# A change to a kernel

A Trainium2 kernel in raw Bass. Each change is traced through the code before it is run; then its result is given, and at the end why.

## The inputs

From the reference program:

~~~python
D_MODEL = 1024
BATCH = 1
SEQ = 512
DEPTH = 1
D_MIX = D_MODEL
D_LRU = D_MIX // 2
D_CONV = D_MIX - D_LRU
LRU_HEADS = 8
LRU_HEAD_DIM = D_LRU // LRU_HEADS
LRU_CONV_WIDTH = 4
LRU_C = 8.0
LRU_A_MIN = 0.9
LRU_A_MAX = 0.999
CONV_GROUPS = 8
CONV_GROUP_DIM = D_CONV // CONV_GROUPS
CONF_KERNEL = 31
PEER_HEADS = 8
PEER_N_KEYS = 128
PEER_N_EXPERTS = PEER_N_KEYS ** 2
PEER_D_QUERY = 256
PEER_HALF = PEER_D_QUERY // 2
PEER_TOPK = 16
PEER_BLOCK = 128
EPS = 1e-6
DEPTH_2 = 2
N_A_LAYERS = DEPTH_2 // 2
N_B_LAYERS = DEPTH_2 - N_A_LAYERS
MEM_TOKENS = 256
D_FF = 2816
HEAD_DIM = 64
MEM_HEADS = 4
MEM_WIDTH = MEM_HEADS * HEAD_DIM
MLSTM_HEADS = 4
MLSTM_HEAD_DIM = 192
MLSTM_WIDTH = MLSTM_HEADS * MLSTM_HEAD_DIM
MLSTM_CHUNK = 128
CONV_WIDTH = 4
DILATED_GROUPS = ((128, 1), (512, 4), (2048, 16))
HEADS_PER_GROUP = 4
N_DIL_HEADS = HEADS_PER_GROUP * len(DILATED_GROUPS)
DIL_WIDTH = N_DIL_HEADS * HEAD_DIM
A_IN_WIDTH = 4 * MLSTM_WIDTH + 2 * MLSTM_HEADS + MEM_WIDTH
def setup_inputs(seed=0):
    out = dict(first_inputs(seed))
    for name, value in second_inputs(seed + 1).items():
        if name != "x":
            out[name + "_2"] = value
    return out
def setup_inputs(seed=0):
    import zlib
    import numpy as np
    out = dict(_drawn_inputs(seed))
    spreads = {}
    factors = {'lru_b_rg': 6.167,
     'lru_b_ig': 5.49,
     'beta_lru': 3.066,
     'beta_conv': 2.846,
     'ffn1_norm_2': 4.884,
     'ffn2_norm_2': 5.554,
     'mix_norm_2': 4.38,
     'mem_norm_2': 8.0,
     'mem_q_norm_2': 8.0,
     'mem_k_norm_2': 8.0,
     'a_h_norm_2': 5.69,
     'b_q_norm_2': 8.0,
     'kv_norm_2': 8.0,
     'kv_k_norm_2': 8.0,
     'rel_bias_2': 3.005}
    for name, (base, spread) in spreads.items():
        noise = np.random.default_rng([zlib.crc32(name.encode()), seed]).standard_normal(out[name].shape)
        drawn = base * np.exp(spread * noise) if base else spread * noise
        out[name] = __import__('jax').numpy.asarray(drawn.astype(out[name].dtype))
    for name, factor in factors.items():
        out[name] = (out[name] * factor).astype(out[name].dtype)
    return out
~~~

## The kernel

This version passes the check below. Parts that the changes do not touch are left out, as marked.

~~~python
from contextlib import ExitStack
import concourse.bass as bass
import numpy as np
from concourse import mybir
FP = mybir.dt.float32
FR = mybir.dt.float32r
BF = mybir.dt.bfloat16
U32 = mybir.dt.uint32
ALU = mybir.AluOpType
ACT = mybir.ActivationFunctionType
AX = mybir.AxisListType.X
P = 128
T = 512
D = 1024
DC = D // P
TT = T // P
# ... lines 17 to 21 left out
HEADS, KEYS, TOPK = 8, 128, 16
HP = 2 * HEADS
EXPERT_GROUP = 8
EXPERT_GROUPS = KEYS // EXPERT_GROUP
FF = 2816
FC = FF // P
MEM_T, MEM_HEADS, HD = 256, 4, 64
# ... lines 29 to 34 left out
DIL_HEADS, DIL_PER_GROUP = 12, 4
DIL_W = DIL_HEADS * HD
DILATIONS = ((128, 1), (512, 4), (2048, 16))
BUCKETS, MAX_DISTANCE = 32, 2048
ML_PIECES = [[(0, 0, 128), (1, 0, 64)], [(1, 64, 64), (2, 0, 128)],
             [(3, 0, 128), (4, 0, 64)], [(4, 64, 64), (5, 0, 128)]]
# ... lines 41 to 46 stand in the diff
    for name, n in (("mix_g", 8), ("ffn_g", 8), ("final_g", 8), ("ffn1_g", 16), ("ffn2_g", 16),
                    ("mix2_g", 16), ("mem_g", 16), ("kv_g", 8), ("lru_w", 16), ("lru_b", 4),
                    ("b_rg", 8), ("b_ig", 8), ("lam", 8), ("conf_w", 124), ("conf_b", 4),
# ... lines 50 to 52 left out
        VEC[name] = at
        at += n
    return at
# ... lines 56 to 59 left out
class Machine:
    def __init__(self, nc, ctx):
        self.nc, self.ctx = nc, ctx
        self.x = self.tensor("residual", DC, T)
        self.n_hi = self.tensor("normed_high", DC, T, dt=FR)
        self.n_lo = self.tensor("normed_low", DC, T, dt=FR)
        self.ring = self.tensor("weight_ring", SLOTS, PANEL)
        self.w_hi = self.tensor("weight_high", PARTS, PANEL, dt=FR)
        self.w_lo = self.tensor("weight_low", PARTS, PANEL, dt=FR)
        self.sum = self.tensor("residual_squares", T)
# ... lines 70 to 72 left out
        self.banks = ctx.enter_context(nc.psum_tensor("banks", [P, 8, T], FP))
        self.bank = [self.banks[:, b, :] for b in range(8)]
        self.reached = {}
        self.sems = {}
        self.loaded = [self.sem(f"panel_loaded{s}") for s in range(SLOTS)]
# ... lines 78 to 83 stand in the diff
        self.spaces = 0
        self.eps = EPS
        self.hidden = self.sem("hidden_ready")
        self.vector_order = Order(self.sem("vector_order"))
        self.scalar_order = Order(self.sem("scalar_order"))
    def tensor(self, name, *dims, dt=FP, ctx=None):
        return (ctx or self.ctx).enter_context(self.nc.sbuf_tensor(name, [P, *dims], dt))
    def sem(self, name):
        if name not in self.sems:
            self.sems[name] = self.ctx.enter_context(self.nc.semaphore(name))
            self.reached[name] = 0
        return self.sems[name]
    def v(self, name, column=0):
        at = VEC[name] + column
# ... lines 98 to 100 left out
        self.m, self.floats, self.at = m, floats, 0
# ... lines 102 to 118 left out
        self.space, self.at = space, at
    def cut(self, at, *dims):
        return self.space.cut(self.at + at, *dims)
class Count:
    def __init__(self, m, name, total):
        self.sem, self.base = m.sem(name), m.reached[name] if name in m.reached else 0
        m.reached[name] = self.base + total
class Order:
    def __init__(self, sem):
        self.sem, self.n = sem, 0
    def step(self, eng, ins):
        ins.then_inc(self.sem, 1)
        self.n += 1
        eng.wait_ge(self.sem, self.n)
def low_count(p):
    return p + 1 + SLOTS
def used_count(p):
    return p + 1 + PARTS
def panel(dram, j, width=None, column=0):
    return dram[bass.ds(j, 1), :, column:column + (width or PANEL)].rearrange("o p n -> p (o n)")
def load_panel(m, sp, p, s, source, width=PANEL):
    sp.wait_ge(m.low, low_count(p - SLOTS))
    sp.dma_start(m.ring[:, s, 0:width], source).then_inc(m.loaded[s], 16)
# ... lines 142 to 149 stand in the diff
    else:
        split_high(m, act, (turn + 1, 0), 0, width)
def split_low(m, pool, n, widths=(PANEL,)):
    first = m.panels
    body = len(widths) * SLOTS if len(widths) > 1 else SLOTS
# ... lines 155 to 170 stand in the diff
def n_lo(m, tokens=slice(0, T)):
    return lambda c: m.n_lo[:, c, tokens]
def weight_panels(m, sp, dram, n, ahead):
    if n > SLOTS:
        with sp.Fori(1, n // SLOTS) as i:
            for s in range(SLOTS):
                load_panel(m, sp, i * SLOTS + (m.panels + s), s, panel(dram, i * SLOTS + s))
    for s, (source, width) in enumerate(ahead):
        load_panel(m, sp, m.panels + n + s, s, source, width)
def panel_products(m, pe, n, tokens=slice(0, T)):
    first, fill0 = m.panels, m.fills // SLOTS
# ... lines 182 to 190 stand in the diff
    sq = m.sum if c == 0 else m.square[:, c % 2, :]
    m.vector_order.step(dve, m.nc.vector.tensor_tensor(sq[:, :] if c == 0 else sq, x, x, ALU.mult))
    if c:
        m.vector_order.step(dve, m.nc.vector.tensor_tensor(m.sum[:, :], m.sum[:, :], sq, ALU.add))
def start(m, io, ahead):
# ... lines 196 to 198 left out
    with nc.Block() as block:
        @block.sync
        def _(sp):
            sp.dma_start(m.const[:, :], io["constants"]).then_inc(loaded, 16)
            sp.dma_start(m.vec[:, :], io["vectors"]).then_inc(loaded, 16)
# ... lines 204 to 209 stand in the diff
        @block.vector
        def _(dve):
            for c in range(DC):
                if c % 2 == 0:
                    dve.wait_ge(x_loaded[c // 2], 16)
                add_squares(m, dve, c)
# ... lines 216 to 221 stand in the diff
        @block.scalar
        def _(act):
            split_high(m, act, (0, 0), 0)
def rms(m, src, dst, gain, chunks, width, scratch=None, residual=False):
    nc = m.nc
    sums = 1 if residual else chunks
    squared = Count(m, "norm_squared", 0 if residual else chunks)
    summed = Count(m, "norm_summed", sums)
    rooted = Count(m, "norm_rooted", 1)
    scaled = Count(m, "norm_scaled", chunks)
    high = Count(m, "norm_high", chunks)
    total = m.bank[7]
    with ExitStack() as ctx:
# ... lines 235 to 237 left out
        with nc.Block() as block:
            @block.scalar
            def _(act):
# ... lines 241 to 245 left out
                nc.scalar.activation(root, total[:, 0:width], ACT.Sqrt, bias=m.eps,
                                     scale=1.0 / (chunks * P)).then_inc(rooted.sem, 1)
                if not callable(dst):
                    input_high(m, act, chunks, lambda c: out[:, c, :], dst, scaled, high)
                elif residual:
                    for c in range(chunks):
                        act.wait_ge(scaled.sem, scaled.base + c + 1)
                        nc.scalar.activation(out[:, c, :], src(c), ACT.Square).then_inc(high.sem, 1)
            @block.tensor
            def _(pe):
# ... lines 256 to 258 left out
                for c in range(0 if residual else chunks):
                    pe.wait_ge(squared.sem, squared.base + c + 1)
                    nc.tensor.matmul(total[:, 0:width], m.const[:, ONES:ONES + P], sq[:, c % 4, :],
                                     start=(c == 0), stop=(c == chunks - 1)).then_inc(summed.sem, 1)
# ... lines 263 to 267 left out
            def _(dve):
# ... lines 269 to 276 left out
                elif residual:
                    dve.wait_ge(high.sem, high.base + 2)
                    m.vector_order.step(dve, nc.vector.tensor_tensor(m.sum[:, :], out[:, 0, :], out[:, 1, :], ALU.add))
                    for c in range(2, chunks):
                        dve.wait_ge(high.sem, high.base + c + 1)
# ... lines 282 to 284 left out
def input_high(m, act, chunks, value, dst, scaled, high):
    for c in range(chunks):
        act.wait_ge(scaled.sem, scaled.base + c + 1)
        m.nc.scalar.activation(m.n_hi[:, dst + c, :], value(c), ACT.Copy).then_inc(high.sem, 1)
def input_low(m, eng, ops, chunks, value, dst, high):
    for c in chunks:
        eng.wait_ge(high.sem, high.base + c + 1)
# ... lines 292 to 294 left out
def linear_add(m, dram, ahead):
    nc = m.nc
    first, turn0 = m.panels, m.panels // SLOTS
    with nc.Block() as block:
# ... lines 299 to 312 left out
        def _(dve):
            for c in range(DC):
                dve.wait_ge(m.used, used_count(first + c))
                m.vector_order.step(dve, nc.vector.tensor_tensor(m.x[:, c, :], m.x[:, c, :], m.bank[c % 4][:, :], ALU.add))
                dve.sem_inc(m.bank_free[c % 4], 1)
# ... lines 318 to 327 left out
def hybrid_branches(m, io, space, ahead):
# ... lines 329 to 348 left out
    first = m.panels
# ... lines 350 to 362 left out
    with nc.Block() as block:
# ... lines 364 to 396 left out
        def _(act):
# ... lines 398 to 402 left out
            for j in range(4 * C4):
# ... lines 404 to 406 left out
                act.wait_ge(m.used, used_count(first + j))
# ... lines 408 to 542 left out
GATHERED = 128
DENSE = T - GATHERED
COPIES = P // GATHERED
PICKS = HEADS * TOPK // COPIES
DENSE_TOKENS = slice(GATHERED, T)
ROUTE_PANELS = 56
SPREAD_PANELS = 24
LATE_PANELS = 16
PARKED = (ROUTE_PANELS + SPREAD_PANELS + LATE_PANELS) // EXPERT_GROUP
ROWS = 4
SPREAD_T = 64
GATE_PARTS = 3
def panels_ahead(dram, at=0, widths=(PANEL,) * SLOTS):
# ... lines 556 to 563 left out
def route(m, io, found):
    nc = m.nc
    first = m.panels
    u_first = first + HP
    U = ROUTE_PANELS
# ... lines 569 to 575 left out
    with ExitStack() as ctx:
# ... lines 577 to 590 left out
        part = take(2, HEADS * TOPK).bitcast(U32)
        partf = take(2, HEADS * TOPK)
        buffers = take(SLOTS, DENSE)
        with nc.Block() as block:
# ... lines 595 to 627 left out
            def _(act):
                for j in range(HP):
                    split_next(m, act, first // SLOTS + j // SLOTS, j % SLOTS)
                    act.wait_ge(m.used, used_count(first + j))
                    m.scalar_order.step(act, nc.scalar.activation(q[:, j, :], m.bank[j % 4][:, :], ACT.Copy))
                    act.sem_inc(m.bank_free[j % 4], 1)
                    act.sem_inc(q_ready, 1)
                for k in range(4 * TT):
                    act.wait_ge(s_done, k + 1)
                    nc.scalar.activation(s[:, 4 * k:4 * k + 4, :].rearrange("p a b -> p (a b)"),
                                         m.bank[4 + k % 4][:, :], ACT.Copy).then_inc(s_evac, 1)
# ... lines 639 to 696 left out
def spread_gates(m, io, found, picked):
    nc = m.nc
    first, turn0, fill0 = m.panels, m.panels // SLOTS, m.fills // SLOTS
    U0 = ROUTE_PANELS
    U = SPREAD_PANELS
# ... lines 702 to 709 left out
    done = m.sem("spread_products")
# ... lines 711 to 713 left out
    gated = m.sem("spread_softmax")
# ... lines 715 to 719 left out
    with ExitStack() as ctx:
# ... lines 721 to 736 left out
        def tokens(row, at):
            return row[:, bass.ds(at, PAIR * BATCH)].rearrange("p (b t) -> p b t", b=PAIR).unsqueeze(2)\
                .to_broadcast([P, PAIR, KEYS, BATCH])
        with nc.Block() as block:
            @block.vector
            def _(dve):
# ... lines 743 to 746 left out
                nc.vector.tensor_tensor(e, e, total.unsqueeze(3).to_broadcast([P, TT, HEADS, TOPK]), ALU.mult)\
                  .then_inc(gated, 1)
# ... lines 749 to 754 left out
                dve.wait_ge(gated, 1)
# ... lines 756 to 760 left out
                dve.sem_inc(done, 2 * PAIR)
                dve.wait_ge(turned, 1)
                value = m.bank[6][:, GATHERED:T]
                for k in range(GATE_PARTS):
                    m.vector_order.step(dve, nc.vector.tensor_copy(gate16[:, k, :], value))
                    if k < GATE_PARTS - 1:
                        m.vector_order.step(dve, nc.vector.tensor_tensor(rest[:, k, :], value, gate16[:, k, :],
                                                                         ALU.subtract))
                        value = rest[:, k, :]
                dve.sem_inc(gt_ready, 1)
# ... lines 771 to 773 left out
                with dve.Fori(0, DENSE // BATCH // PAIR // 2) as i:
                    for h in range(2):
                        t0 = i * (2 * PAIR * BATCH) + h * PAIR * BATCH
                        dve.wait_ge(done, i * (2 * PAIR) + (h + 1) * PAIR)
# ... lines 778 to 787 left out
            def _(pool):
                for h in range(2):
                    pool.sem_inc(gate_stored[h], 16)
                split_low(m, pool, U)
            @block.tensor
            def _(pe):
                pe.sem_inc(evac, BATCHES)
                pe.wait_ge(gated, 1)
# ... lines 796 to 798 left out
                                                  found[:, t, w * P:(w + 1) * P], m.const[:, IDENT:IDENT + P])
                ins.then_inc(turned, 1)
# ... lines 801 to 809 stand in the diff
                            h, place = b // PAIR, b % PAIR
                            if place == 0:
# ... lines 812 to 821 left out
                            ins.then_inc(done, 1)
            @block.scalar
            def _(act):
# ... lines 825 to 830 left out
                def turn(i, r):
                    act.wait_ge(gate_stored[r], i * 16 + 16)
                    for s in range(SLOTS):
                        activate(m, act, buffers, i * 2 + (turn0 + r), s, turn0 - U0 // SLOTS, activated, stored)
                        for b in range(BATCHES):
                            k = s * BATCHES + b
                            act.wait_ge(done, i * (2 * SLOTS * BATCHES) + (r * SLOTS * BATCHES + k + 2 * PAIR + 1))
                            out = stage[r][:, :, k * BATCH:(k + 1) * BATCH]
                            nc.scalar.activation(out.rearrange("p a t -> p t a"),
                                                 m.bank[4 + b][:, :].rearrange("p (t a) -> p t a", t=BATCH),
                                                 ACT.Copy).then_inc(evac, 1)
# ... lines 842 to 847 left out
            def _(sp):
                def turn(i, r):
# ... lines 850 to 863 left out
                if TURNS % 2:
                    turn(TURNS // 2, 0)
                for s in range(SLOTS):
                    sp.wait_ge(stored[s], 16 + 16 * (U0 + U) // SLOTS)
                for r in range(2):
                    sp.wait_ge(gate_stored[r], 16 + 16 * ((TURNS + 1 - r) // 2))
    m.panels += U
    m.fills += U
LATE_STEPS = LATE_PANELS
PARKED_STEPS = PARKED * EXPERT_GROUP
EXPERT_GROUPS_LEFT = EXPERT_GROUPS - PARKED
# ... lines 875 to 883 stand in the diff
        self.expert = m.tensor("picked_experts", PICKS, dt=U32, ctx=ctx)
        self.gate = m.tensor("picked_gates", PICKS, ctx=ctx)
    def open_rows(self, m, ctx):
        self.rows = m.tensor("picked_rows", ROWS, 2 * D, ctx=ctx)
        self.hidden = m.tensor("picked_hidden", PICKS, ctx=ctx)
        self.active = m.tensor("picked_active", PICKS, ctx=ctx)
        self.weight = m.tensor("picked_weight", PICKS, ctx=ctx)
        self.fold = m.tensor("picked_fold", GATHERED, ctx=ctx)
        self.loaded = [m.sem(f"picked_loaded{r}") for r in range(ROWS)]
# ... lines 893 to 902 left out
def fetch_rows(m, pool, io, picked, step):
    for k in range(PICKS):
        if FETCH_AT[k] == step:
            if k >= ROWS:
                pool.wait_ge(picked.added, k - ROWS + 1)
            m.nc.gpsimd.indirect_dma_start(
                picked.rows[:, k % ROWS, :], None, io["expert_rows"],
                bass.IndirectOffsetOnAxis(ap=picked.expert[:, k:k + 1], axis=0)).then_inc(picked.loaded[k % ROWS], 16)
def use_rows(m, dve, picked, step):
    for k in range(PICKS):
        halves = picked.rows[:, k % ROWS, :].rearrange("p (w a n) -> p w a n", w=2, a=2)
        if DOT_AT[k] == step:
            dve.wait_ge(picked.loaded[k % ROWS], 16 * (k // ROWS + 1))
            m.nc.vector.scalar_tensor_tensor(out=halves[:, 0], in0=halves[:, 0], scalar=1.0, in1=picked.token,
                                             op0=ALU.mult, op1=ALU.mult, accum_out=picked.hidden[:, k:k + 1])\
                .then_inc(picked.dotted, 1)
        if ADD_AT[k] == step:
            dve.wait_ge(picked.weighed, k + 1)
            dve.wait_ge(picked.added, k)
            m.nc.vector.scalar_tensor_tensor(out=picked.total, in0=halves[:, 1], scalar=picked.weight[:, k:k + 1],
                                             in1=picked.total, op0=ALU.mult, op1=ALU.add).then_inc(picked.added, 1)
def weigh_rows(m, act, picked, step):
    for k in range(PICKS):
        if DOT_AT[k] + 1 == step:
            act.wait_ge(picked.dotted, k + 1)
            m.nc.scalar.activation(picked.active[:, k:k + 1], picked.hidden[:, k:k + 1], ACT.Gelu_apprx_tanh)\
                .then_inc(picked.activated, 1)
# ... lines 930 to 940 stand in the diff
    U = LATE_PANELS
    U0 = ROUTE_PANELS + SPREAD_PANELS
    u_first, u_turn = m.panels, (m.panels - U0) // SLOTS
    first, turn0, fill0 = m.panels + U, (m.panels + U) // SLOTS, (m.fills + U) // SLOTS
# ... lines 945 to 951 stand in the diff
    with ExitStack() as ctx:
        space = Space(m, ctx, "parked", 2 * E * DENSE + (2 + SLOTS) * DENSE)
        gates = space.take(DENSE // SPREAD_T, E * SPREAD_T)
        value = space.take(E, DENSE)
        tmp = space.take(2, DENSE)
        buffers = space.take(SLOTS, DENSE)
        hi = [m.tensor(f"parked_high{h}", E, DENSE, dt=FR, ctx=ctx) for h in range(2)]
        lo = [m.tensor(f"parked_low{h}", E, DENSE, dt=FR, ctx=ctx) for h in range(2)]
        by_token = gates.rearrange("p n (j t) -> p n j t", j=E)
        doubled = picked.rows[:, ROWS - 1, 0:D].rearrange("p (c k t) -> p c k t", c=DC, k=COPIES)
        def gate(dve, g, h, c):
            nc.vector.tensor_tensor(tmp[:, c % 2, :].rearrange("p (n t) -> p n t", t=SPREAD_T),
                                    value[:, c, :].rearrange("p (n t) -> p n t", t=SPREAD_T),
                                    by_token[:, :, c, :], ALU.mult).then_inc(product, 1)
            dve.wait_ge(product, g * E + (c + 1))
            nc.vector.tensor_copy(hi[h][:, c, :], tmp[:, c % 2, :]).then_inc(high, 1)
            dve.wait_ge(high, g * E + (c + 1))
            nc.vector.tensor_tensor(lo[h][:, c, :], tmp[:, c % 2, :], hi[h][:, c, :].bitcast(FP), ALU.subtract)\
              .then_inc(gated, 1)
# ... lines 971 to 999 stand in the diff
                for k in range(U):
                    activate(m, act, buffers, (u_first + k) // SLOTS, k % SLOTS, u_turn, activated, stored)
                    weigh_rows(m, act, picked, k)
                for k in range(N):
                    split_next(m, act, turn0 + k // SLOTS, k % SLOTS)
                    weigh_rows(m, act, picked, U + k)
            @block.tensor
            def _(pe):
                pe.wait_ge(picked.doubled, 1)
                for c in range(DC):
                    ins = nc.tensor.transpose(m.bank[4 + c // 4][:, c % 4 * P:(c % 4 + 1) * P],
                                              doubled[:, c].rearrange("p k t -> p (k t)"), m.const[:, IDENT:IDENT + P])
# ... lines 1012 to 1024 stand in the diff
            @block.vector
            def _(dve):
                def add(g, c):
                    dve.wait_ge(m.used, g * E + used_count(first + c))
                    x = m.x[:, c, DENSE_TOKENS]
                    nc.vector.tensor_tensor(x, x, m.bank[c % SLOTS][:, 0:DENSE], ALU.add)\
                      .then_inc(m.bank_free[c % SLOTS], 1)
                own = lambda part: part[:, :, 0:GATHERED].bitcast(FP).unsqueeze(2).to_broadcast([P, DC, COPIES, GATHERED])
                nc.vector.tensor_tensor(doubled, own(m.n_hi), own(m.n_lo), ALU.add).then_inc(picked.doubled, 1)
                ident = m.const[:, IDENT:IDENT + P]
                m.vector_order.step(dve, nc.vector.tensor_copy(picked.fold[:, :], ident[:, 0:GATHERED]))
                for k in range(1, COPIES):
                    m.vector_order.step(dve, nc.vector.tensor_tensor(
# ... lines 1038 to 1057 stand in the diff
    nc = m.nc
    E = EXPERT_GROUP
    GROUPS = EXPERT_GROUPS_LEFT
    first, turn0, fill0 = m.panels, m.panels // SLOTS, m.fills // SLOTS
    START = 2 * PARKED * E
    ROUND = 2 * E // SLOTS
    fetched = m.sem("expert_gates_fetched")
    activated = m.sem("expert_activated")
    product = m.sem("expert_products")
    high = m.sem("expert_high")
    gated = m.sem("expert_gated")
    with ExitStack() as ctx:
        space = Space(m, ctx, "experts", E * DENSE + (SLOTS + 2) * DENSE)
        gates = space.take(DENSE // SPREAD_T, E * SPREAD_T)
        buffers = space.take(SLOTS, DENSE)
        tmp = space.take(2, DENSE)
        hi = m.tensor("expert_high", E, DENSE, dt=FR, ctx=ctx)
        lo = m.tensor("expert_low", E, DENSE, dt=FR, ctx=ctx)
# ... lines 1076 to 1080 left out
        with nc.Block() as block:
            @block.sync
            def _(sp):
                def fetch(g):
                    sp.wait_ge(gated, g * E + E)
                    sp.dma_start(gates, io["gates"][bass.ds(g + PARKED, 1)].rearrange("o p n t -> p (o n) t"))\
                      .then_inc(fetched, 16)
# ... lines 1088 to 1092 left out
                fetch(GROUPS - 1)
                g = GROUPS - 1
                for k in range(2 * E):
                    p = g * 2 * E + SLOTS + k
                    if k < 2 * E - SLOTS:
                        load_panel(m, sp, first + p, k % SLOTS, panel(io["experts"], START + p))
                    else:
                        source, width = ahead[k - 2 * E + SLOTS]
                        load_panel(m, sp, first + p, k % SLOTS, source, width)
# ... lines 1102 to 1123 stand in the diff
                            for c in range(DC):
                                ins = nc.tensor.matmul(merged[:, c * GATHERED:(c + 1) * GATHERED],
                                                       total[:, c * P:(c + 1) * P], picked.fold[:, :],
                                                       start=(c % per_bank == 0), stop=(c % per_bank == per_bank - 1),
                                                       skip_group_check=True)
                            ins.then_inc(picked.merged, 1)
                with pe.Fori(0, GROUPS - 1) as g:
                    group(g, False)
                group(GROUPS - 1, True)
            @block.scalar
            def _(act):
                for g in range(GROUPS):
                    for k in range(2 * E):
                        s = k % SLOTS
                        split_next(m, act, g * ROUND + (turn0 + k // SLOTS), s)
                        if k < E:
                            act.wait_ge(m.used, g * (2 * E) + used_count(first + k))
                            act.wait_ge(gated, g * E + (k + E + 1 - SLOTS))
# ... lines 1142 to 1144 left out
                            act.sem_inc(m.bank_free[s], 1)
                        weigh_rows(m, act, picked, step0 + g * 2 * E + k)
                        if g == GROUPS - 1 and k == 1:
                            act.wait_ge(picked.added, PICKS)
# ... lines 1149 to 1151 left out
            def _(dve):
                dve.sem_inc(gated, E)
                for g in range(GROUPS):
                    last = g == GROUPS - 1
                    step = step0 + g * 2 * E
                    dve.wait_ge(fetched, g * 16 + 16)
                    dve.wait_ge(m.used, g * (2 * E) + used_count(first - 1))
                    for c in range(E):
# ... lines 1160 to 1164 left out
                        nc.vector.tensor_copy(hi[:, c, :], tmp[:, c % 2, :]).then_inc(high, 1)
                        dve.wait_ge(high, g * E + (c + 1))
                        nc.vector.tensor_tensor(lo[:, c, :], tmp[:, c % 2, :], hi[:, c, :].bitcast(FP), ALU.subtract)\
                          .then_inc(gated, 1)
# ... lines 1169 to 1174 left out
                    for c in range(DC):
                        dve.wait_ge(m.used, g * (2 * E) + used_count(first + E + c))
                        x = m.x[:, c, DENSE_TOKENS]
                        ins = nc.vector.tensor_tensor(x, x, m.bank[c % SLOTS][:, 0:DENSE], ALU.add)
                        if last:
                            m.vector_order.step(dve, ins)
                            dve.sem_inc(m.bank_free[c % SLOTS], 1)
# ... lines 1182 to 1187 left out
DOWN_WIDTHS = (8 * P, 8 * P, (FC - 16) * P)
# ... lines 1189 to 1194 left out
def swiglu(m, gate_w, up_w, down_w, ahead):
    nc = m.nc
    run = m.panels
    first, turn0, fill0 = m.panels, m.panels // SLOTS, m.fills // SLOTS
    down, down_fill0 = first + 2 * FC, fill0 + 2 * FC // SLOTS
    DOWN = 3 * DC
    product = Count(m, "hidden_product", FC)
    high = Count(m, "hidden_high", FC)
    ready = Count(m, "hidden_ready", FC)
    with ExitStack() as ctx:
        sg = m.square
        hi = m.tensor(f"hidden_high{run}", FC, T, dt=FR, ctx=ctx)
        lo = m.tensor(f"hidden_low{run}", FC, T, dt=FR, ctx=ctx)
        at = lambda t, f: t[:, bass.ds(f, 1), :].rearrange("p o t -> p (o t)")
        with nc.Block() as block:
            @block.sync
            def _(sp):
# ... lines 1212 to 1214 left out
                for k in range(DOWN):
                    c, part = divmod(k, 3)
# ... lines 1217 to 1221 left out
            def _(pool):
                split_low(m, pool, 2 * FC)
                m.panels += 2 * FC
                split_low(m, pool, DOWN, DOWN_WIDTHS)
                m.panels -= 2 * FC
            @block.tensor
            def _(pe):
                panel_products(m, pe, 2 * FC)
                pe.wait_ge(ready.sem, ready.base + FC + 2)
# ... lines 1231 to 1240 stand in the diff
            def _(act):
                with act.Fori(0, FC // 2) as i:
                    for s in range(SLOTS):
                        split_next(m, act, i + turn0, s)
                        if s % 2 == 0:
                            v = s // 2
                            act.wait_ge(m.used, i * SLOTS + used_count(first + s))
                            act.wait_ge(ready.sem, i * 2 + (ready.base + v + 1))
# ... lines 1249 to 1254 left out
            def _(dve):
                with dve.Fori(0, FC // 2) as i:
                    for v in range(2):
                        f = i * 2 + v
                        dve.wait_ge(m.bank_free[2 * v], i + (fill0 + 2))
                        dve.wait_ge(m.used, i * SLOTS + used_count(first + 2 * v + 1))
# ... lines 1261 to 1263 left out
                        dve.sem_inc(m.bank_free[2 * v + 1], 1)
                        nc.vector.tensor_copy(at(hi, f), sg[:, v, :]).then_inc(high.sem, 1)
                        dve.wait_ge(high.sem, f + (high.base + 1))
                        nc.vector.tensor_tensor(at(lo, f), sg[:, v, :], at(hi, f).bitcast(FP), ALU.subtract)\
                          .then_inc(ready.sem, 1)
                for c in range(DC):
                    dve.wait_ge(m.used, used_count(down + 3 * c + 2))
# ... lines 1271 to 1273 left out
                    dve.sem_inc(m.bank_free[c % 4], 1)
# ... lines 1275 to 1315 left out
def memory_keys_values(m, io, contexts):
# ... lines 1317 to 1323 left out
    done = m.sem("memory_products")
    read = m.sem("memory_read")
    with ExitStack() as own:
# ... lines 1327 to 1340 left out
        with nc.Block() as block:
# ... lines 1342 to 1347 left out
            def _(pe):
                for i in range(LAYERS):
# ... lines 1350 to 1352 left out
                    for j in range(4):
# ... lines 1354 to 1361 left out
                        ins.then_inc(done, 1)
            @block.scalar
            def _(act):
                for k in range(4 * LAYERS):
                    i, j = divmod(k, 4)
                    act.wait_ge(done, k + 1)
                    dst = keys[i][:, j, :] if j < 2 else values[i][:, j - 2, :]
                    nc.scalar.activation(dst, m.bank[4 + j][:, 0:MEM_T], ACT.Copy).then_inc(read, 1)
# ... lines 1370 to 1374 left out
        self.q, self.k, self.value, self.span = q, k, value, span
        self.bias, self.group, self.chunk, self.off = bias, group, chunk, off
def memory_heads(q, memory, first_group, first_chunk):
    keys, values = memory
    heads = []
    for h in range(MEM_HEADS):
        c, off = h // 2, HD * (h % 2)
        heads.append(Head(q=lambda t, c=c, off=off: q[off:off + HD, c, t * P:(t + 1) * P],
                          k=lambda a, b, c=c, off=off: keys[off:off + HD, c, a * P:b * P],
                          value=lambda s, h=h: values[:, s, h * HD:(h + 1) * HD],
# ... lines 1385 to 1387 left out
def attention(m, heads, groups, space):
    nc = m.nc
    H = len(heads)
# ... lines 1391 to 1394 left out
    N = TT * H
# ... lines 1396 to 1409 left out
    with nc.Block() as block:
        @block.tensor
        def _(pe):
            def product(t, h):
                head, g = heads[h], t * H + h
                lo, hi = head.span(t)
# ... lines 1416 to 1425 left out
            for t in range(TT):
                for h in range(H):
                    head, g = heads[h], t * H + h
                    lo, hi = head.span(t)
# ... lines 1430 to 1433 left out
                for h in range(H):
                    head, g = heads[h], t * H + h
                    lo, hi = head.span(t)
# ... lines 1437 to 1447 left out
        def _(dve):
            order = m.vector_order
            for t in range(TT):
                for h in range(H):
                    head, g = heads[h], t * H + h
                    lo, hi = head.span(t)
# ... lines 1454 to 1464 left out
                for h in range(H):
                    lo, hi = heads[h].span(t)
# ... lines 1467 to 1481 left out
                for h in range(H):
                    lo, hi = heads[h].span(t)
# ... lines 1484 to 1494 left out
        def _(act):
# ... lines 1496 to 1500 left out
            for t in range(TT):
                act.wait_ge(top_ready.sem, top_ready.base + t + 1)
                for h in range(H):
                    lo, hi = heads[h].span(t)
# ... lines 1505 to 1508 left out
                for h in range(H):
                    head, g = heads[h], t * H + h
                    lo, hi = head.span(t)
# ... lines 1512 to 1522 left out
        bank = m.bank[4 + j % 4]
# ... lines 1524 to 1539 left out
def mlstm_cell(m, io, memory, space, ahead):
# ... lines 1541 to 1544 left out
    C = ML_CHUNKS
# ... lines 1546 to 1562 left out
    first = m.panels
# ... lines 1564 to 1570 left out
    R = ML_HEADS
# ... lines 1572 to 1651 left out
    weights = m.sem("ml_weights_ready")
# ... lines 1653 to 1727 left out
    gated, high = Count(m, "ml_gated", C), Count(m, "ml_high", C)
# ... lines 1729 to 1767 left out
    space.at = values_at
    attention(m, memory_heads(qm, memory, 0, C), MEM_HEADS, space)
def shared_keys_values(m, io, ahead, ctx):
    nc = m.nc
    K6 = DIL_W // P
    N = 2 * K6
    first = m.panels
# ... lines 1775 to 1814 left out
def dilated_attention(m, io, shared, memory, space, ahead):
# ... lines 1816 to 1824 left out
    first = m.panels
# ... lines 1826 to 1871 left out
    for h in range(DIL_HEADS):
        c, off, g = h // 2, HD * (h % 2), h // DIL_PER_GROUP
        span = (lambda t: (max(t - 1, 0), t + 1)) if g == 0 else (lambda t: (0, t + 1))
        heads.append(Head(
            q=lambda t, c=c, off=off: q[off:off + HD, c, t * P:(t + 1) * P],
            k=lambda a, b, c=c, off=off: keys[off:off + HD, c, a * P:b * P],
            value=lambda s, h=h: values[:, s, h * HD:(h + 1) * HD], span=span,
            bias=lambda t, h=h, span=span: bias[:, h, (TT - 1 - t + span(t)[0]) * P:T],
            group=h % DIL_PER_GROUP, chunk=c, off=off))
# ... lines 1881 to 1899 left out
        picked = Picked(m, kept)
# ... lines 1901 to 1968 left out
def layouts(a):
    f = {k: np.asarray(v) for k, v in a.items()}
    io = {"constants": constants(), "second": second_constants()}
# ... lines 1972 to 1986 left out
        put(name, np.concatenate([g, g], axis=1).T)
# ... lines 1988 to 1993 left out
    gates = np.zeros((P, 4 * LRU_C4, P), np.float32)
# ... lines 1995 to 2009 left out
    for which in (1, 2):
# ... lines 2011 to 2030 left out
def build(nc, shapes):
    io = {}
    for name, (shape, dtype) in shapes.items():
        io[name] = nc.dram_tensor(f"in_{name}", shape, mybir.dt.from_np(dtype), kind="ExternalInput").ap()
    io["out"] = nc.dram_tensor("out", (P, DC, T), FP, kind="ExternalOutput").ap()
    io["gates"] = nc.dram_tensor("expert_gates", (EXPERT_GROUPS, P, DENSE // SPREAD_T, EXPERT_GROUP * SPREAD_T), FP).ap()
    io["parked"] = nc.dram_tensor("parked_activations", (PARKED * EXPERT_GROUP, P, DENSE), FP).ap()
# ... lines 2038 to 2048 left out
~~~

## The check

Each version is built for the chip and then run in the instruction-level simulator with its race detector on. The run must end, and the outputs must be finite and agree with the reference within bounds. A version can fail by a data race, a semaphore race, a deadlock, NaN or inf, wrong values, a read of memory that it has not written, or a refusal by the build. The simulator fills memory that was never written with NaN and refuses most reads of bytes that still belong to an earlier tile.

## Change 1, to the kernel above

~~~diff
--- before.py
+++ after.py
@@ -41,6 +41,7 @@
 SLOTS = 4
 PANEL = DC * P
 PARTS = 2
+HALF = PANEL // 2
 VEC = {}
 def _vec_columns():
     at = 0
@@ -78,6 +79,9 @@
         self.high = self.sem("panels_high")
         self.low = self.sem("panels_low")
         self.used = self.sem("panels_used")
+        self.half_high = self.sem("panels_half_high")
+        self.half_low = self.sem("panels_half_low")
+        self.half_used = self.sem("panels_half_used")
         self.bank_free = [self.sem(f"bank_free{b}") for b in range(SLOTS)]
         self.panels = 0
         self.fills = 0
@@ -142,8 +146,10 @@
 def split_high(m, act, p, s, width=PANEL):
     turn, k = p
     act.wait_ge(m.loaded[s], turn * 16 + 16)
+    act.wait_ge(m.half_used, turn * SLOTS + used_count(k - PARTS))
+    m.nc.scalar.activation(m.w_hi[:, s % PARTS, 0:HALF], m.ring[:, s, 0:HALF], ACT.Copy).then_inc(m.half_high, 1)
     act.wait_ge(m.used, turn * SLOTS + used_count(k - PARTS))
-    m.nc.scalar.activation(m.w_hi[:, s % PARTS, 0:width], m.ring[:, s, 0:width], ACT.Copy).then_inc(m.high, 1)
+    m.nc.scalar.activation(m.w_hi[:, s % PARTS, HALF:width], m.ring[:, s, HALF:width], ACT.Copy).then_inc(m.high, 1)
 def split_next(m, act, turn, s, width=PANEL):
     if s + 1 < SLOTS:
         split_high(m, act, (turn, s + 1), s + 1, width)
@@ -155,16 +161,27 @@
     with pool.Fori(0, n // body) as i:
         for k in range(body):
             s, width = k % SLOTS, widths[k % len(widths)]
-            pool.wait_ge(m.high, i * body + (first + k + 1))
-            m.nc.gpsimd.tensor_tensor(m.w_lo[:, s % PARTS, 0:width], m.ring[:, s, 0:width],
-                                      m.w_hi[:, s % PARTS, 0:width].bitcast(FP), ALU.subtract).then_inc(m.low, 1)
-def part_products(m, out, s, chunks, hi, lo, first, last):
+            split_low_panel(m, pool, i * body + (first + k), s, width)
+def split_low_panel(m, pool, p, s, width=PANEL):
+    for ready, done, at in ((m.half_high, m.half_low, slice(0, HALF)), (m.high, m.low, slice(HALF, width))):
+        pool.wait_ge(ready, p + 1)
+        m.nc.gpsimd.tensor_tensor(m.w_lo[:, s % PARTS, at], m.ring[:, s, at], m.w_hi[:, s % PARTS, at].bitcast(FP),
+                                  ALU.subtract).then_inc(done, 1)
+def part_products(m, pe, at, out, s, chunks, hi, lo, first, last, ready=None):
+    half = HALF // P
+    pe.wait_ge(m.half_low, at)
     for c in range(chunks):
+        if c == half:
+            pe.wait_ge(m.low, at)
+        if ready:
+            ready(c)
         w_hi = m.w_hi[:, s % PARTS, c * P:(c + 1) * P]
         w_lo = m.w_lo[:, s % PARTS, c * P:(c + 1) * P]
         m.nc.tensor.matmul(out, w_hi, hi(c), start=(first and c == 0), stop=False)
         m.nc.tensor.matmul(out, w_hi, lo(c), start=False, stop=False)
         ins = m.nc.tensor.matmul(out, w_lo, hi(c), start=False, stop=(last and c == chunks - 1))
+        if c == half - 1:
+            ins.then_inc(m.half_used, 1)
     return ins
 def n_hi(m, tokens=slice(0, T)):
     return lambda c: m.n_hi[:, c, tokens]
@@ -182,9 +199,8 @@
     width = tokens.stop - tokens.start
     with pe.Fori(0, n // SLOTS) as i:
         for s in range(SLOTS):
-            pe.wait_ge(m.low, i * SLOTS + low_count(first + s))
             pe.wait_ge(m.bank_free[s], i + (fill0 + 1))
-            part_products(m, m.bank[s][:, 0:width], s, DC, n_hi(m, tokens), n_lo(m, tokens), True, True)\
+            part_products(m, pe, i * SLOTS + low_count(first + s), m.bank[s][:, 0:width], s, DC, n_hi(m, tokens), n_lo(m, tokens), True, True)\
                 .then_inc(m.used, 1)
 def add_squares(m, dve, c):
     x = m.x[:, c, :]
@@ -204,6 +220,7 @@
             for k in range(4):
                 sp.dma_start(m.x[:, 2 * k:2 * k + 2, :], io["x"][:, 2 * k:2 * k + 2, :]).then_inc(x_loaded[k], 16)
             sp.sem_inc(m.low, SLOTS)
+            sp.sem_inc(m.half_low, SLOTS)
             for s, (source, width) in enumerate(ahead):
                 load_panel(m, sp, s, s, source, width)
             sp.wait_ge(loaded, 32)
@@ -216,6 +233,7 @@
         @block.tensor
         def _(pe):
             pe.sem_inc(m.used, PARTS)
+            pe.sem_inc(m.half_used, PARTS)
             pe.sem_inc(m.hidden, 2)
             for b in range(SLOTS):
                 pe.sem_inc(m.bank_free[b], 1)
@@ -801,9 +819,8 @@
                 pe.wait_ge(gt_ready, 2)
                 with pe.Fori(0, U // SLOTS) as i:
                     for s in range(SLOTS):
-                        pe.wait_ge(m.low, i * SLOTS + low_count(first + s))
                         pe.wait_ge(m.bank_free[s], i + (fill0 + 1))
-                        part_products(m, m.bank[s][:, 0:DENSE], s, DC, n_hi(m, DENSE_TOKENS), n_lo(m, DENSE_TOKENS),
+                        part_products(m, pe, i * SLOTS + low_count(first + s), m.bank[s][:, 0:DENSE], s, DC, n_hi(m, DENSE_TOKENS), n_lo(m, DENSE_TOKENS),
                                       True, True).then_inc(m.used, 1)
                         for b in range(BATCHES):
                             k = s * BATCHES + b
@@ -875,9 +892,15 @@
 FIRST_EXPERT_STEP = LATE_STEPS + PARKED_STEPS
 LAST_GROUP_STEP = FIRST_EXPERT_STEP + (EXPERT_GROUPS_LEFT - 1) * 2 * EXPERT_GROUP
 FIRST_DOT = 5
-DOT_AT = [FIRST_DOT + k * (LAST_GROUP_STEP - 2 - FIRST_DOT) // (PICKS - 1) for k in range(PICKS)]
+LAST_DOT = LAST_GROUP_STEP - 2
+PARKED_SHARE = 0.8
+def dot_steps():
+    weights = [PARKED_SHARE if LATE_STEPS <= step < FIRST_EXPERT_STEP else 1.0 for step in range(FIRST_DOT, LAST_DOT + 1)]
+    reached = np.cumsum(weights) / sum(weights) * (PICKS - 1)
+    return [FIRST_DOT + int(np.searchsorted(reached, k + 1e-9)) for k in range(PICKS - 1)] + [LAST_DOT]
+DOT_AT = dot_steps()
 ADD_AT = [at + 2 for at in DOT_AT]
-FETCH_AT = [0] * ROWS + [ADD_AT[k - ROWS] + 2 for k in range(ROWS, PICKS)]
+FETCH_AT = [0] * ROWS + [min(ADD_AT[k - ROWS] + 2, DOT_AT[k]) for k in range(ROWS, PICKS)]
 assert all(FETCH_AT[k] <= DOT_AT[k] for k in range(PICKS)) and ADD_AT[-1] == LAST_GROUP_STEP
 class Picked:
     def __init__(self, m, ctx):
@@ -930,11 +953,6 @@
             act.wait_ge(picked.activated, k + 1)
             m.nc.scalar.activation(picked.weight[:, k:k + 1], picked.active[:, k:k + 1], ACT.Copy,
                                    scale=picked.gate[:, k:k + 1]).then_inc(picked.weighed, 1)
-def split_low_panel(m, pool, p):
-    s = p % SLOTS
-    pool.wait_ge(m.high, p + 1)
-    m.nc.gpsimd.tensor_tensor(m.w_lo[:, s % PARTS, :], m.ring[:, s, :], m.w_hi[:, s % PARTS, :].bitcast(FP),
-                              ALU.subtract).then_inc(m.low, 1)
 def parked_experts(m, io, picked):
     nc = m.nc
     E = EXPERT_GROUP
@@ -945,7 +963,8 @@
     N = PARKED * E
     activated = m.sem("parked_activated")
     stored = [m.sem(f"parked_stored{s}") for s in range(SLOTS)]
-    fetched = m.sem("parked_fetched")
+    fetched = [m.sem(f"parked_fetched{h}") for h in range(2)]
+    H = E // 2
     product = m.sem("parked_products")
     high = m.sem("parked_high")
     gated = m.sem("parked_gated")
@@ -971,29 +990,41 @@
         with nc.Block() as block:
             @block.sync
             def _(sp):
-                def fetch(g):
-                    sp.wait_ge(gated, g * E + E)
-                    sp.dma_start(gates, io["gates"][bass.ds(g, 1)].rearrange("o p n t -> p (o n) t")).then_inc(fetched, 16)
-                    sp.dma_start(value, io["parked"][bass.ds(g * E, E)].rearrange("a p t -> p a t")).then_inc(fetched, 16)
-                def load(g):
+                def fetch(g, half):
+                    sp.wait_ge(gated, g * E + (E if half else H))
+                    places = slice(half * H * SPREAD_T, (half + 1) * H * SPREAD_T)
+                    sp.dma_start(gates[:, :, places], io["gates"][bass.ds(g, 1), :, :, places].rearrange("o p n t -> p (o n) t"))\
+                      .then_inc(fetched[half], 16)
+                    sp.dma_start(value[:, half * H:(half + 1) * H, :],
+                                 io["parked"][bass.ds(g * E + half * H, H)].rearrange("a p t -> p a t"))\
+                      .then_inc(fetched[half], 16)
+                def load(g, c):
+                    load_panel(m, sp, g * E + (first + SLOTS + c), c % SLOTS, panel(io["experts"], g * E + (N + SLOTS + c)))
+                def group(g, ahead):
                     for c in range(E):
-                        load_panel(m, sp, g * E + (first + SLOTS + c), c % SLOTS, panel(io["experts"], g * E + (N + SLOTS + c)))
-                fetch(0)
+                        load(g, c)
+                        if c == 1 and ahead >= 1:
+                            fetch(g + 1, 1)
+                        if c == 5 and ahead >= 2:
+                            fetch(g + 2, 0)
+                fetch(0, 0)
+                fetch(0, 1)
                 for k in range(U):
                     load_panel(m, sp, u_first + SLOTS + k, k % SLOTS, panel(io["experts"], U0 + SLOTS + k))
                     sp.wait_ge(activated, U0 + k + 1)
                     sp.dma_start(panel(io["parked"], U0 + k, DENSE), buffers[:, k % SLOTS, :]).then_inc(stored[k % SLOTS], 16)
                 for s in range(SLOTS):
                     sp.wait_ge(stored[s], 16 + 16 * (U0 + U) // SLOTS)
-                with sp.Fori(0, PARKED - 1) as g:
-                    fetch(g + 1)
-                    load(g)
-                load(PARKED - 1)
+                fetch(1, 0)
+                with sp.Fori(0, PARKED - 2) as g:
+                    group(g, 2)
+                group(PARKED - 2, 1)
+                group(PARKED - 1, 0)
             @block.gpsimd
             def _(pool):
                 pool.wait_ge(picked.turned, 1)
                 for k in range(U + N):
-                    split_low_panel(m, pool, u_first + k)
+                    split_low_panel(m, pool, u_first + k, k % SLOTS)
                     fetch_rows(m, pool, io, picked, k)
             @block.scalar
             def _(act):
@@ -1012,13 +1043,12 @@
                 ins.then_inc(picked.turned, 1)
                 panel_products(m, pe, U, DENSE_TOKENS)
                 def group(g, h):
-                    pe.wait_ge(gated, g * E + 2 * E)
                     for c in range(E):
                         s = c % SLOTS
-                        pe.wait_ge(m.low, g * E + low_count(first + c))
+                        gate_ready = (lambda k: pe.wait_ge(gated, g * E + (E + k + 1))) if c == 0 else None
                         pe.wait_ge(m.bank_free[s], g * 2 + (fill0 + c // SLOTS + 1))
-                        part_products(m, m.bank[s][:, 0:DENSE], s, E, lambda k: hi[h][:, k, :], lambda k: lo[h][:, k, :],
-                                      True, True).then_inc(m.used, 1)
+                        part_products(m, pe, g * E + low_count(first + c), m.bank[s][:, 0:DENSE], s, E, lambda k: hi[h][:, k, :],
+                                      lambda k: lo[h][:, k, :], True, True, gate_ready).then_inc(m.used, 1)
                 with pe.Fori(0, PARKED // 2) as i:
                     for h in range(2):
                         group(i * 2 + h, h)
@@ -1038,20 +1068,21 @@
                         picked.fold[:, :], picked.fold[:, :], ident[:, k * GATHERED:(k + 1) * GATHERED], ALU.add))
                 m.vector_order.step(dve, nc.vector.memset(picked.total, 0.0))
                 dve.sem_inc(gated, E)
-                dve.wait_ge(fetched, 32)
                 for c in range(E):
+                    if c % H == 0:
+                        dve.wait_ge(fetched[c // H], 32)
                     gate(dve, 0, 0, c)
                 dve.wait_ge(picked.turned, 1)
                 for k in range(U):
                     use_rows(m, dve, picked, k)
                 for g in range(PARKED):
-                    if g < PARKED - 1:
-                        dve.wait_ge(fetched, 32 * (g + 2))
                     for c in range(E):
                         if g < PARKED - 1:
+                            if c % H == 0:
+                                dve.wait_ge(fetched[c // H], 32 * (g + 2))
                             gate(dve, g + 1, (g + 1) % 2, c)
+                        use_rows(m, dve, picked, U + g * E + c)
                         add(g, c)
-                        use_rows(m, dve, picked, U + g * E + c)
     m.panels += U + N
     m.fills += U + N
 def experts(m, io, picked, ahead):
@@ -1102,22 +1133,21 @@
             @block.gpsimd
             def _(pool):
                 for k in range(GROUPS * 2 * E):
-                    split_low_panel(m, pool, first + k)
+                    split_low_panel(m, pool, first + k, k % SLOTS)
                     fetch_rows(m, pool, io, picked, step0 + k)
             @block.tensor
             def _(pe):
                 def group(g, last):
                     for k in range(2 * E):
                         s = k % SLOTS
-                        pe.wait_ge(m.low, g * (2 * E) + low_count(first + k))
                         pe.wait_ge(m.bank_free[s], g * ROUND + (fill0 + k // SLOTS + 1))
                         out = m.bank[s][:, 0:DENSE]
                         if k < E:
-                            ins = part_products(m, out, s, DC, n_hi(m, DENSE_TOKENS), n_lo(m, DENSE_TOKENS), True, True)
+                            ins = part_products(m, pe, g * (2 * E) + low_count(first + k), out, s, DC, n_hi(m, DENSE_TOKENS), n_lo(m, DENSE_TOKENS), True, True)
                         else:
-                            if k == E:
-                                pe.wait_ge(gated, g * E + 2 * E)
-                            ins = part_products(m, out, s, E, lambda c: hi[:, c, :], lambda c: lo[:, c, :], True, True)
+                            gate_ready = (lambda c: pe.wait_ge(gated, g * E + (E + c + 1))) if k == E else None
+                            ins = part_products(m, pe, g * (2 * E) + low_count(first + k), out, s, E,
+                                                lambda c: hi[:, c, :], lambda c: lo[:, c, :], True, True, gate_ready)
                         ins.then_inc(m.used, 1)
                         if last and k == 2:
                             pe.wait_ge(picked.copied, 1)
@@ -1231,10 +1261,9 @@
                 with pe.Fori(0, 2) as i:
                     for k in range(DOWN // 2):
                         b, part = divmod(k, 3)
-                        pe.wait_ge(m.low, i * (DOWN // 2) + low_count(down + k))
                         if part == 0:
                             pe.wait_ge(m.bank_free[b], i + (down_fill0 + 1))
-                        part_products(m, m.bank[b][:, :], k % SLOTS, DOWN_WIDTHS[part] // P,
+                        part_products(m, pe, i * (DOWN // 2) + low_count(down + k), m.bank[b][:, :], k % SLOTS, DOWN_WIDTHS[part] // P,
                                       lambda c: hi[:, part * 8 + c, :], lambda c: lo[:, part * 8 + c, :],
                                       part == 0, part == 2).then_inc(m.used, 1)
             @block.scalar
~~~

### Trace

**Step 1. Hunks in order.**
- `HALF = PANEL // 2` = 512; new semaphores `half_high`, `half_low`, `half_used`.
- `split_high`: ACT writes `w_hi` in two pieces, `0:HALF` and `HALF:width`.
- `split_low_panel`: Pool writes `w_lo` in the same two pieces.
- `part_products`: waits inside, optional `ready(c)`, `half_used` after chunk 3.
- `panel_products`, `spread_gates`, swiglu: the low wait moves inside `part_products`.
- `start`: seeds `half_low` with 4 and `half_used` with 2.
- `DOT_AT`/`FETCH_AT`: new schedule of picks.
- `parked_experts`: `fetched` becomes two semaphores, fetches become halves; PE gate waits go per chunk; `use_rows` moves ahead of `add`.
- `experts`: per-chunk gate waits, new argument of `split_low_panel`.

**Step 2. Widths and chunks.** Do the two pieces tile every panel? `PANEL` = 8·128 = 1024. `DOWN_WIDTHS` = 1024, 1024, 6·128 = 768. The second piece is 512:1024 or 512:768, never empty in the printed widths. Chunks are 8 or 6 (`E` = `DC` = 8); `half` = 4, so chunk 3 always posts `half_used`, chunk 4 always waits `m.low`, and the returned instruction is chunk 7 or 5. No matmul carries both increments. Chunks 0–3 read columns 0:512 only, exactly what `half_low` covers.

**Step 3. Counts of the new semaphores.** Panel p = 0: ACT waits `half_used` ≥ `used_count(-2)` = 1; PE seeds 2 in the same block. p = 2: needs 3 = 2 + panel 0's first half. In general p needs p+1, so panel p−2 is past chunk 3. `half_low`: seed 4, PE waits p+5, which needs Pool's first piece of panels 0..p. `half_high`: Pool waits p+1 with no seed, and ACT posts one per panel. Only PE posts `half_used`, and only Pool posts `half_low` after SP's seed, so no foreign increment can meet a wait early. Call sites in omitted lines cannot be inspected; the printed ones all go through `part_products`.

**Step 4. Overwrites of `w_hi`, `w_lo` and the ring.** Can ACT overwrite `w_hi[:, s % 2, 0:HALF]` while Pool or PE still reads panel p−2? PE passed `pe.wait_ge(m.half_low, at)` for p−2 before chunk 0, so Pool's first-piece read is finished; `half_used` is on the third matmul of chunk 3, and the tensor page of the Trainium skill says matmuls start and complete in program order. The second piece still waits `m.used`, as before. Pool's `w_lo` first-piece write follows `half_high`, hence the same `half_used`. Chunks 4–7 read disjoint columns.

The ring is subtler: `load_panel` waits only `m.low`, posted by Pool's second piece, while the first piece reads `ring[:, s, 0:HALF]` and posts `half_low`. Does `low` imply the first read is finished? The Trainium skill's GPSIMD page has each Q7 core start instruction N+1 when its share of N is done, and an instruction complete when all eight cores are done. Completion of the second piece therefore covers every core's share of the first. ACT's read of the first half is covered through Pool's wait on `half_high`. The warning about cores reading one another's partitions does not bite: the two pieces have equal partitions and disjoint columns. This closes on completion order, not issue order.

**Step 5. Does a split panel add a circular wait?** ACT for p waits `half_used` and then `used`, both of p−2. PE on p−2 needs Pool's two pieces of p−2, which need ACT's two pieces of p−2, issued earlier. The bank wait now precedes the low wait; `bank_free[s]` comes from readers of panel p−4. No cycle.

**Step 6. Pick schedule.** `LATE_STEPS` = 16, `PARKED` = 96/8 = 12, `FIRST_EXPERT_STEP` = 112, `LAST_GROUP_STEP` = 160, `LAST_DOT` = 158, `PICKS` = 128. Weights sum to 11 + 76.8 + 47 = 134.8; one step advances 0.942 or 0.754 picks, below 1, so steps are distinct. k=0 gives 5, k=1 gives 6, k=126: `reached[152]` = 126.06, step 157, then 158. Hence `DOT_AT[k]` ≥ `DOT_AT[k-4]` + 4 and the `min` gives `ADD_AT[k-4]` + 2. Both assertions hold: the last `ADD_AT` is 160. Each fetch from k = 4 on waits for `added` of a step two earlier, so Pool does not block on a later DVE step.

**Step 7. Half fetches.** `gated` is 8 + gates done. `fetch(0,0)` needs 4, `fetch(0,1)` needs 8: both met by the seed. `fetch(1,0)` needs 12, i.e. gates 0–3 of group 0 finished, whose bytes it replaces; `fetch(1,1)` needs 16. Middle, g = 5: `fetch(6,1)` needs 56 = 8 + 48, and `fetch(7,0)` needs 60 = 8 + 48 + 4. Last: Fori g = 9 issues `fetch(10,1)` and `fetch(11,0)`; `group(10, 1)` issues `fetch(11,1)`. Every group gets both halves once.

DVE waits `fetched[c // H]` ≥ 32·(g+2) for group g+1. The DMA page warns about two transfers on one semaphore; each wait asks for the full 32 of the pair, and the next pair on that half starts only after gates that passed this wait. Columns `half*256..` of `(j t)` match j = 0–3 and 4–7. `fetch(1,0)` follows the `stored` waits; group 0's activations were stored before this block, as the waits ending `spread_gates` show.

**Step 8. Can SP block a load that others need?** After `load(g,1)` panels through 8g+5 are requested; `fetch(g+1,1)` needs gate (g,7), which needs adds (g−1,0..6), all on loaded panels. After `load(g,5)`, `fetch(g+2,0)` needs gate (g+1,3), hence adds (g,0..2); panels through 8g+9 are requested. DVE's gate (g+1,4) needs `fetch(g+1,1)`, behind `load(g,1)`, which needs `used` of panel 8g−1 only. For g = 0 this is the last late panel. No cycle.

**Step 9. `use_rows` before `add`.** At step U+k, DVE may wait for ACT's `weighed` or Pool's row. ACT at that step has split panel k+1, needing `used` of k−1, which needs add k−5; Pool's step needs panel k's split. Neither needs add k. SP's fetches ahead of panel k+1 need gates that DVE has already done. `DOT_AT + 1` is printed for the activation and the weighing copy, and the add comes at +2.

**Step 10. Per-chunk gates on PE.** Parked: chunk k of c = 0 waits 8g + 8 + k + 1, exactly gate (g,k), posted by the `lo` write after `high`. Later panels of the group follow on PE after all eight. Buffer `hi[h]` is rewritten two groups later, after add (g,7) waited panel 7's `used`. Experts: the same count at k == E; the rewrite follows `used_count(first - 1)` of the next group. PE stalled mid-panel holds nothing that gate c needs, since panels 0–7 precede it.

**Step 11. Weighing.** No fault followed from the printed lines. The riskiest new access is the ring reload behind only `m.low`; it closes on `(m.high, m.low, slice(HALF, width))` being Pool's later instruction on the same cores. What remains is how strictly the detector treats that order and the omitted call sites. The forecast is that the version passes.

Verdict before the run: it passes the check (chance of passing: 80 in 100).

### Result

The version passed the check. It also gave the right result on a Trainium2 chip.

## Why change 1 passed

A near version failed with a data race:

~~~text
RaceCondition: Single-core race (core 0)
WRITE(weight_high) without proper synchronization with prior op READ(weight_high) which is PE instruction #9592, but this WRITE is only synchronized with PE instructions through #9590.
Prior Instruction I-11560 :  PE Matmult out=[dt.float32@banks_set:[[4096, 128], [1, 512]]] in=[dt.float32r@hidden_low296_set+9728:[[11264, 128], [1, 512]], dt.float32r@weight_high_set+384:[[2048, 128], [1, 128]]] start_tensor_calc=False stop_tensor_calc=False tile_size=(128, 128) tile_position=(0, 0) 
[cut]
~~~

From that version to this one:

~~~diff
--- before.py
+++ after.py
@@ -42,4 +42,5 @@
 PANEL = DC * P
 PARTS = 2
+HALF = PANEL // 2
 VEC = {}
 def _vec_columns():
@@ -138,6 +139,4 @@
 def used_count(p):
     return p + 1 + PARTS
-def half_columns(width):
-    return width // P // 2 * P
 def panel(dram, j, width=None, column=0):
     return dram[bass.ds(j, 1), :, column:column + (width or PANEL)].rearrange("o p n -> p (o n)")
@@ -148,9 +147,8 @@
     turn, k = p
     act.wait_ge(m.loaded[s], turn * 16 + 16)
-    half = half_columns(width)
     act.wait_ge(m.half_used, turn * SLOTS + used_count(k - PARTS))
-    m.nc.scalar.activation(m.w_hi[:, s % PARTS, 0:half], m.ring[:, s, 0:half], ACT.Copy).then_inc(m.half_high, 1)
+    m.nc.scalar.activation(m.w_hi[:, s % PARTS, 0:HALF], m.ring[:, s, 0:HALF], ACT.Copy).then_inc(m.half_high, 1)
     act.wait_ge(m.used, turn * SLOTS + used_count(k - PARTS))
-    m.nc.scalar.activation(m.w_hi[:, s % PARTS, half:width], m.ring[:, s, half:width], ACT.Copy).then_inc(m.high, 1)
+    m.nc.scalar.activation(m.w_hi[:, s % PARTS, HALF:width], m.ring[:, s, HALF:width], ACT.Copy).then_inc(m.high, 1)
 def split_next(m, act, turn, s, width=PANEL):
     if s + 1 < SLOTS:
@@ -166,11 +164,10 @@
             split_low_panel(m, pool, i * body + (first + k), s, width)
 def split_low_panel(m, pool, p, s, width=PANEL):
-    half = half_columns(width)
-    for ready, done, at in ((m.half_high, m.half_low, slice(0, half)), (m.high, m.low, slice(half, width))):
+    for ready, done, at in ((m.half_high, m.half_low, slice(0, HALF)), (m.high, m.low, slice(HALF, width))):
         pool.wait_ge(ready, p + 1)
         m.nc.gpsimd.tensor_tensor(m.w_lo[:, s % PARTS, at], m.ring[:, s, at], m.w_hi[:, s % PARTS, at].bitcast(FP),
                                   ALU.subtract).then_inc(done, 1)
 def part_products(m, pe, at, out, s, chunks, hi, lo, first, last, ready=None):
-    half = chunks // 2
+    half = HALF // P
     pe.wait_ge(m.half_low, at)
     for c in range(chunks):
~~~

The easiest place to break is the boundary between two panels of different width that share one `w_hi` part. In swiglu, `DOWN_WIDTHS` gives 1024, 1024, 768. Two panels after a 768-wide one comes a 1024-wide one in the same `s % PARTS`, and its first ACT copy waits only `half_used`. So the columns released must contain the columns overwritten. `half = HALF // P` is 4 for every panel, and each first copy writes `0:HALF`, columns 0 to 511: the reads of chunks 0 to 3.

The near version took the boundary from each panel's own width. For 768, `chunks // 2` is 3, so `half_used` came after chunk 2 and released columns 0 to 383; the later panel wrote 0 to 511.

The message matches. The prior read is `weight_high_set+384`, chunk 3, with `hidden_low` at 9728 = 19·512, hidden chunk 16 + 3, so part 2. PE #9590 is likely chunk 2's last matmul, which carries `half_used`; #9592 is chunk 3's product with the low part, two later. The writer is likely ACT's first-half copy. The deciding rule comes from the code and the message: a semaphore covers only what precedes its increment.

The trace in hindsight. The forecast was right. Step 2 decided it ("Chunks 0–3 read columns 0:512 only", for 8 or 6 chunks), with step 4 placing `half_used` on chunk 3's third matmul. The case of neighbours with unequal widths was covered by this but never run by hand.

Step 5 is false in "`bank_free[s]` comes from readers of panel p−4". In swiglu's down loop the bank is `k // 3`, waited only at part 0. On the second trip panel `down + 12 + 3b` waits for the add after `down + 3b + 2`, which is p−10. The no-cycle finding stands.

Steps 3 and 11 left call sites to omitted lines; the pass settles those doubts for this run, and the detector's view of the ring reload.

To carry over. When a buffer's release is split into parts, check that the columns freed by each early increment contain those the next writer of that slot overwrites, especially where successive panels differ in width.
